# A change to a kernel

A Trainium2 kernel in Tile. Each change is traced through the code before it is run; then its result is given, and at the end why.

## The inputs

From the reference program:

~~~python
D_MODEL = 1024
BATCH = 1
SEQ = 1024
DEPTH = 1
MIX_WIDTH = D_MODEL
GDN_WIDTH = MIX_WIDTH // 2
GDN_HEAD_DIM = 64
GDN_HEADS = GDN_WIDTH // GDN_HEAD_DIM
GDN_CHUNK = 64
CONV_K = 5
SGU_WIDTH = MIX_WIDTH - GDN_WIDTH
SGU_GROUPS = 4
SGU_GROUP_DIM = SGU_WIDTH // SGU_GROUPS
SGU_CHUNK = 128
FF_DIM = 4 * D_MODEL
EPS = 1e-6
SPLIT_SIZES = (GDN_WIDTH, GDN_WIDTH, GDN_WIDTH, GDN_WIDTH,
               GDN_HEADS, GDN_HEADS, GDN_HEADS, GDN_HEADS,
               SGU_WIDTH, SGU_WIDTH)
SPLIT_POINTS = tuple(int(s) for s in np.cumsum(SPLIT_SIZES)[:-1])
IN_COLS = sum(SPLIT_SIZES)
kernel_name = "hybrid_gdn_sgu_encoder_block"
_first_inputs = setup_inputs
_narrow_inputs = setup_inputs
~~~

The reference program's inputs, by name, type and shape:

~~~text
x: float32 [1, 1024, 1024]
norm_mix: float32 [1, 1024]
w_in: float32 [1, 1024, 3104]
conv_w: float32 [1, 5, 1536]
a_log_fwd: float32 [1, 8]
dt_bias_fwd: float32 [1, 8]
a_log_bwd: float32 [1, 8]
dt_bias_bwd: float32 [1, 8]
gdn_norm: float32 [1, 64]
sgu_v_norm: float32 [1, 4, 128]
sgu_w: float32 [1, 4, 128, 128]
sgu_b: float32 [1, 4, 128]
sgu_out_norm: float32 [1, 4, 128]
w_out: float32 [1, 1024, 1024]
norm_ffn: float32 [1, 1024]
w_ff1: float32 [1, 1024, 4096]
w_ff2: float32 [1, 4096, 1024]
norm_final: float32 [1024]
~~~

## The kernel

This version passes the check below. Parts that the changes do not touch are left out, as marked.

~~~python
import math
from contextlib import ExitStack
import numpy as np
import concourse.bass as bass
import concourse.tile as tile
from concourse import mybir
from concourse._compat import with_exitstack
F32 = mybir.dt.float32
F32R = mybir.dt.float32r
I32 = mybir.dt.int32
AF = mybir.ActivationFunctionType
ALU = mybir.AluOpType
AX = mybir.AxisListType
PSUM = bass.MemoryType.PSUM
DRAM = bass.MemoryType.DRAM
P = 128
S = 1024
D = 1024
NT = D // P
NB = S // P
NH = 8
DH = 64
NPAIR = NH // 2
NF = 32
EPS = 1e-6
class Lane:
    def __init__(self, name=''):
        self.name = name
        self.q, self.cost, self.ready = [], None, 0.0
    def head(self):
        while self.q:
            gen, at = self.q[0]
            if self.cost is None:
                self.ready = max(self.ready, at)
                self.cost = next(gen, None)
            while callable(self.cost) and self.cost():
                self.cost = next(gen, None)
            if self.cost is not None:
                break
            self.q.pop(0)
        return self.cost
class Kern:
    AHEAD = 4.0
    URGENT = ("chunk0", "chunk1", "scan")
    BEHIND = ("main", "g0", "g1", "g2")
    def __init__(self, tc, ctx, a, out):
        self.tc, self.nc, self.ctx, self.a, self.out = tc, tc.nc, ctx, a, out
        self.t = dict(pe=0.0, dve=0.0, act=0.0, pool=0.0)
        self.end = 0.0
        self.after = None
        self.lanes = {k: Lane(k) for k in ("scan", "norm", "gate", "chunk0", "chunk1", "prep", "conv", "conv0", "conv1", "l0", "l1", "l2", "g0", "g1", "g2", "sgu", "sgo", "mix")}
    def side(self, lane, *gens):
        self.lanes[lane].q += [(g, self.end) for g in gens]
    def tick(self, cost, ready, chain=True):
        w, end = cost.split(), ready
        for e, c in zip(w[::2], w[1::2]):
            if e == "lat":
                end = ready = ready + float(c)
                continue
            self.t[e] = max(self.t[e], ready) + float(c)
            end = max(end, self.t[e] + 0.2)
            if chain or e == "pe":
                ready = self.t[e] + 0.2
        return end
    def step(self, lane, chain=True):
        self.end = lane.ready = self.tick(lane.cost, lane.ready, chain)
        gen = lane.q[0][0]
        with ExitStack() as st:
            if lane.name in self.URGENT:
                st.enter_context(self.tc.high_priority(offset=100))
            if self.after is not None and lane.name in self.BEHIND:
                st.enter_context(self.tc.issue_after(self.after.ins))
            lane.cost = next(gen, None)
        if lane.cost is None:
            lane.q.pop(0)
    def start(self, lane):
        e = lane.cost.split()[0]
        if e in ("pe", "lat"):
            return lane.ready
        return max(lane.ready if lane.ready > self.t[e] else 0.0, self.t[e] - self.AHEAD)
    def run(self, *main, until=lambda: False):
        m = Lane("main")
        m.q = [(g, 0.0) for g in main]
        while not until():
            if main and m.head() is None:
                return
            lanes = [l for l in self.lanes.values() if isinstance(l.head(), str)]
            go = next((l for l in lanes if self.start(l) <= self.t["pe"]), None)
            if go is None and isinstance(m.cost, str):
                m.ready = self.t["pe"]
                self.step(m, False)
                continue
            if go is None:
                if not lanes:
                    assert not main and not any(l.q for l in self.lanes.values())
                    return
                go = min(lanes, key=self.start)
                self.t["pe"] = max(self.t["pe"], self.start(go))
            self.step(go)
    def idle(self, *lanes):
        return lambda: not any(self.lanes[k].head() for k in lanes)
    def pool(self, name, bufs=1, ctx=None, **kw):
        return (ctx or self.ctx).enter_context(self.tc.tile_pool(name=name, bufs=bufs, **kw))
    def rsqrt(self, out, in_, scale=1.0, mul=1.0):
        nc = self.nc
        nc.gpsimd.tensor_scalar(in_, in_, scale / mul ** 2, EPS / mul ** 2, ALU.mult, ALU.add)
        nc.gpsimd.tensor_tensor(out, in_, self.mhalf.broadcast_to(list(out.shape)), ALU.pow)
    def mm3(self, ps, lh, ll, rh, rl, start, stop):
        mm = self.nc.tensor.matmul
        mm(ps, lh, rh, start=start, stop=False)
        mm(ps, lh, rl, start=False, stop=False)
        mm(ps, ll, rh, start=False, stop=stop)
    def load_w(self, src, raw, w, lo):
        nc = self.nc
        nc.sync.dma_start(raw, src)
        nc.scalar.copy(w[:, 0], raw)
        lo.tensor_tensor(w[:, 1], raw, w[:, 0].bitcast(F32), ALU.subtract)
        return w
    def load_in(self, src, shape):
        raw = self.rawp.tile([P] + shape, F32, tag="raw", name="raw")
        w = self.wp.tile([P, 2] + shape, F32R, tag="w", name="w")
        return self.load_w(src, raw, w, self.nc.gpsimd)
    def consts(self):
        nc, a = self.nc, self.a
        cp = self.cp = self.pool("const")
        c = self.c = cp.tile([P, 128 + 64 * 3], F32, name="cst")
        self.ident = c[:, 0:128]
        self.mask_a = c[:, 128:256].rearrange("p (r i) -> p r i", i=64)
        self.i64 = c[:, 256:320]
        sm = cp.tile([P, 8 + 60 + 4 + 8 + 4 + 1], F32, name="smallc")
        nc.sync.dma_start(sm, a["small"])
        self.nmix = sm[:, 0:8]
        self.convw = sm[:, 8:68].rearrange("p (c t) -> p c t", t=5)
        self.sgub = sm[:, 68:72]
        self.nffn = sm[:, 72:80]
        self.ogain = sm[:, 80:84]
        self.gdng = sm[:, 84:85]
        self.mhalf = cp.tile([P, 1], F32, name="mhalf")
        nc.vector.memset(self.mhalf, -0.5)
        gr = self.gr = cp.tile([P, 2, 16], F32, name="gater")
        self.alog, self.dtb = gr[:, 0], gr[:, 1]
        self.cg = cp.tile([P, 2, NPAIR, NB, 2], F32, name="cg")
        self.eg = cp.tile([P, 2, NPAIR, NB, 2], F32, name="eg")
        self.kd = cp.tile([P, 2, NPAIR, NB, 2], F32, name="kd")
        self.gl = cp.tile([P, NPAIR, NB, 2, 2], F32, name="gl")
        self.beta = cp.tile([P, 2, NPAIR, NB, 2], F32, name="beta")
        self.rstd = cp.tile([P, NB], F32, name="rstd")
    def late_consts(self):
        self.nc.sync.dma_start(self.c, self.a["cst"])
        self.nc.sync.dma_start(self.gr, self.a["gatep"].partition_broadcast(P))
    def load_x(self, dt, xp, raw):
        nc = self.nc
        h = xp.tile([P, S], F32R, name=f"xh{dt}")
        l = xp.tile([P, S], F32R, name=f"xl{dt}")
        g = self.nmix[:, dt:dt + 1]
        k = 2 if dt == 0 else 1
        for i in range(k):
            s = slice(i * S // k, (i + 1) * S // k)
            nc.sync.dma_start(raw[:, s], self.a["xT"][dt][:, s])
            nc.scalar.activation(h[:, s], raw[:, s], AF.Copy, scale=g)
            nc.vector.scalar_tensor_tensor(l[:, s], raw[:, s], g, h[:, s].bitcast(F32), ALU.mult, ALU.subtract)
        self.xh.append(h)
        self.xl.append(l)
    def tok_mm(self, ps, b, w, dts):
        tb = slice(b * P, (b + 1) * P)
        for dt in dts:
            wd = w[dt // 4]
            self.mm3(ps, self.xh[dt][:, tb], self.xl[dt][:, tb], wd[:, 0, dt % 4], wd[:, 1, dt % 4],
                     dt == 0, dt == NT - 1)
    def first(self, xp):
        nc, a, tkx, tkp = self.nc, self.a, self.tkx, self.tkp
        N = 288
        tmp = tkp.tile([P, 1024], F32, tag="V", name="tmp")
        sml = tkp.tile([P, 1024], F32, tag="VT", name="sml")
        ss = sml[:, 0:NB]
        acc = [self.psd() for _ in range(3)] + [self.psg() for _ in range(5)]
        two = [tkx.tile([P, 2, S], F32, tag=k, name="xraw") for k in ("n", "A")]
        one = lambda: self.rawp.tile([P, S], F32, tag="raw", name="xraw")
        w = []
        for dt in range(NT):
            if dt in (0, 1, 4, 7):
                k = 1 if dt in (0, 7) else 3
                pool, tag = {0: (self.wp, "w"), 1: (self.wp, "w"), 4: (tkx, "cm"), 7: (tkp, "tbd")}[dt]
                raw = self.cvp.tile([P, k, N], F32, tag="ca", name="raw", bufs=2)
                t = self.load_w(a["wz1"][:, dt:dt + k], raw, pool.tile([P, 2, k, N], F32R, tag=tag, name="w"), nc.gpsimd)
                w += [t[:, :, i] for i in range(k)]
            self.load_x(dt, xp, two[dt // 2 - 1][:, dt % 2] if 2 <= dt < 6 else one())
            if dt == 0:
                self.late_consts()
            for b in range(NB):
                tb = slice(b * P, (b + 1) * P)
                self.mm3(acc[b][:, :N], self.xh[dt][:, tb], self.xl[dt][:, tb], w[dt][:, 0], w[dt][:, 1],
                         dt == 0, dt == NT - 1)
        for b in range(NB):
            xr = (tkx, "tok") if b % 2 else (self.cvp, "cx")
            xr = xr[0].tile([P, D], F32, tag=xr[1], name="xtok", bufs=2)
            nc.sync.dma_start(xr, a["x"][b])
            nc.scalar.activation(xr, xr, AF.Square, accum_out=ss[:, b:b + 1])
        self.w0 = self.load_in(a["wqkv"][0], [NT, P])
        raw = tkp.tile([P, 3, N], F32, tag="nod", name="raw")
        for b in range(3):
            (nc.scalar.copy if b == 1 else nc.vector.tensor_copy)(raw[:, b], acc[b][:, :N])
            acc[b] = raw[:, b]
        self.rsqrt(self.rstd, ss, 1.0 / D)
        gt = tmp[:, 0:256].rearrange("p (b c) -> p b c", b=NB)
        for b in range(NB):
            nc.vector.tensor_scalar(gt[:, b], acc[b][:, 256:288], self.rstd[:, b:b + 1], None, ALU.mult)
            self.evac_z(acc[b], b, 1)
        return gt, tmp, sml
    def evac_z(self, ps, b, h):
        nc = self.nc
        if b % 4 == 0:
            self.zt = self.sgup.tile([P, 4, 256], F32, tag="uv", name="zt", bufs=2)
        nc.scalar.activation(self.zt[:, b % 4], ps[:, 0:256], AF.Silu, scale=self.rstd[:, b:b + 1])
        if b % 4 == 3:
            nc.sync.dma_start(self.z_d[b - 3:b + 1, :, h * 256:h * 256 + 256].rearrange("b t c -> t b c"), self.zt)
    def project(self):
        nc = self.nc
        late, self.taps, self.uv = [], set(), 2
        qkv = lambda p: [("q", p, j) for j in range(3)]
        items = []
        for c in "01z23abcd":
            items += qkv(int(c)) if c.isdigit() else [("z", 0, 0)] if c == "z" else [("s", "abcd".index(c), 0)]
        def load(kind, p, j):
            if kind == "q":
                return self.load_in(self.a["wqkv"][p * 3 + j], [NT, P])
            return [self.load_in(self.a["ws"][p, h] if kind == "s" else self.a["wz0"][h], [4, 256]) for h in range(2)]
        def flush(n):
            while len(late) > n:
                f, *args = late.pop(0)
                f(*args)
        w = self.w0
        for it, (kind, p, j) in enumerate(items):
            nxt = None
            if kind == "q":
                n = p * 3 + j - 2
                yield lambda: n < 0 or n in self.taps
                for h in range(2):
                    yield "pe 2.6" + (" act 1 pool 2.3" if h else "")
                    if h == 0:
                        x = self.cvp.tile([P, S + 4], F32, tag="cx", name="cx", bufs=2)
                        nc.gpsimd.memset(x[:, 0:2], 0.0)
                        nc.gpsimd.memset(x[:, S + 2:S + 4], 0.0)
                    else:
                        nxt = load(*items[it + 1])
                    ps = self.psd()
                    th = slice(h * 512, h * 512 + 512)
                    for dt in range(NT):
                        if dt == NT // 2:
                            yield "pe 2.6 dve .6"
                        self.mm3(ps, w[:, 0, dt], w[:, 1, dt], self.xh[dt][:, th], self.xl[dt][:, th],
                                 dt == 0, dt == NT - 1)
                    late.append((self.evac_qkv, ps, x, h, p, j))
                    flush(1)
            else:
                for h in range(2):
                    if kind == "s":
                        yield lambda: self.uv > 0
                    for i in range(4):
                        yield "pe 2.6 act .4" + (" act 1 pool 2.3" if h and i == 1 else "")
                        if i == 0 and kind == "s":
                            self.uv -= 1
                            uv = self.sgup.tile([P, 4, 256], F32, tag="uv", name="uv", bufs=2)
                        if h and i == 1 and it + 1 < len(items):
                            nxt = load(*items[it + 1])
                        ps = self.psd()
                        self.tok_mm(ps[:, :256], h * 4 + i, w, range(NT))
                        late.append((self.evac_sgu, ps, uv, i, p, h) if kind == "s" else (self.evac_z, ps, h * 4 + i, 0))
                        flush(1)
            w = nxt
        flush(0)
    def evac_qkv(self, ps, x, h, p, j):
        self.nc.vector.tensor_tensor(x[:, 2 + h * 512:514 + h * 512], ps, self.rrow[:, h * 512:h * 512 + 512],
                                     ALU.mult)
        if h == 1:
            self.side("conv", self.conv(p, j, x))
    def evac_sgu(self, ps, uv, i, g, h):
        b = h * 4 + i
        self.nc.scalar.activation(uv[:, i], ps[:, :256], AF.Gelu, scale=self.rstd[:, b:b + 1])
        if i == 3:
            self.side("sgu", self.sgu(g, h, uv))
    def gates(self, gt, tmp, sml):
        nc = self.nc
        n = [P, NB, 16]
        sums = self.tkp.tile([P, 4, P], F32, tag="lane", name="sums")
        nc.sync.dma_start(sums, self.a["sums"])
        carve = lambda i: tmp[:, 256 + i * 128:384 + i * 128]
        e, t, s, s2 = (carve(i).rearrange("p (b c) -> p b c", b=NB) for i in range(4))
        yield "pe .2 dve .2 lat 4"
        rst = self.psg()
        nc.tensor.transpose(rst[:NB, :P], self.rstd, self.ident)
        rsr = sml[:NB, 128:256]
        nc.vector.tensor_copy(rsr, rst[:NB, :P])
        nc.sync.dma_start(self.rs_d.rearrange("(b t) -> b t", t=P), rsr)
        nc.sync.dma_start(self.rrow, self.rs_d.partition_broadcast(P))
        yield "act 4"
        ba = self.beta
        for r in range(2):
            nc.scalar.activation(ba[:, r].rearrange("p q b t -> p b q t"),
                                 gt[:, :, r * 8:r * 8 + 8].rearrange("p b (q t) -> p b q t", t=2), AF.Sigmoid)
        ea = sml[:, 8:24]
        nc.scalar.activation(ea, self.alog, AF.Exp)
        nc.vector.tensor_tensor(t, gt[:, :, 16:32], self.dtb.unsqueeze(1).broadcast_to(n), ALU.add)
        nc.scalar.activation(e, t, AF.Abs)
        nc.scalar.activation(e, e, AF.Exp, scale=-1.0)
        yield "dve 5"
        nc.vector.tensor_scalar(s2, e, 2.0, None, ALU.add)
        nc.vector.reciprocal(s, s2)
        nc.vector.tensor_tensor(s, s, e, ALU.mult)
        nc.vector.tensor_tensor(s2, s, s, ALU.mult)
        nc.vector.tensor_scalar(e, s2, 1.0 / 17, 1.0 / 15, ALU.mult, ALU.add)
        nc.vector.tensor_tensor(e, e, s2, ALU.mult)
        for k in (13, 11, 9, 7, 5, 3):
            nc.vector.scalar_tensor_tensor(e, e, 1.0 / k, s2, ALU.add, ALU.mult)
        nc.vector.scalar_tensor_tensor(e, e, 1.0, s, ALU.add, ALU.mult)
        nc.vector.tensor_scalar(t, t, 0.0, None, ALU.max)
        nc.vector.scalar_tensor_tensor(t, e, 2.0, t, ALU.mult, ALU.add)
        nc.vector.scalar_tensor_tensor(t, t, -1.0, ea.unsqueeze(1).broadcast_to(n), ALU.mult, ALU.mult)
        yield "pe .6 dve .3"
        pc = self.psg()
        for r in range(2):
            g = t[:, :, r * 8:r * 8 + 8].rearrange("p b (q t) -> p q b t", t=2)
            nc.tensor.matmul(pc[:, r * 64:r * 64 + 64], sums[:, r], g, start=True, stop=True)
        for r in range(2):
            g = t[:, :, r * 8:r * 8 + 8].rearrange("p b (q t) -> p q b t", t=2)
            for c in range(2):
                nc.tensor.matmul(pc[:, 128 + (r * 2 + c) * 64:192 + (r * 2 + c) * 64], sums[:, 2 + c], g,
                                 start=True, stop=True)
        v = lambda x: x.rearrange("p r q b t -> p r (q b t)")
        w = pc[:, 0:128].rearrange("p (r k) -> p r k", r=2)
        nc.vector.tensor_copy(v(self.cg), w)
        tot = pc[:, 128:384].rearrange("p (r c k) -> p r c k", r=2, c=2)
        for c in range(2):
            h = slice(c * 64, c * 64 + 64)
            nc.vector.tensor_tensor(v(self.kd)[h], tot[h, :, c], v(self.cg)[h], ALU.subtract)
        for r in range(2):
            h = slice(r * 64, r * 64 + 64)
            nc.scalar.activation(self.gl[h].rearrange("p q b t c -> p (q b t) c"),
                                 tot[h, r].rearrange("p c k -> p k c"), AF.Exp)
        yield "pe .1 dve .4 lat 2"
        pt = self.psg()
        nc.tensor.transpose(pt[:, :P], self.cg.rearrange("p r q b t -> p (r q b t)"), self.ident)
        row = tmp[:, 768:896].rearrange("p (c i) -> p c i", c=2)
        nc.vector.tensor_copy(row, pt[:, :P].rearrange("p (c i) -> p c i", c=2))
        neg = tmp[:, 896:1024].rearrange("p (c i) -> p c i", c=2)
        nc.vector.tensor_scalar(neg[64:128], row[64:128], -1.0, None, ALU.mult)
        for c in range(2):
            for k, src in enumerate((row[0:64], neg[64:128], row[64:128])):
                nc.sync.dma_start(self.row_d[c, k], src[:, c])
        self.ncg = self.cp.tile([P, 2, NPAIR, NB, 2], F32, name="ncg")
        nc.vector.tensor_copy(self.ncg[:, 0], self.cg[:, 0])
        nc.vector.tensor_scalar(self.ncg[:, 1], self.cg[:, 1], -1.0, None, ALU.mult)
        nc.scalar.activation(v(self.eg), v(self.cg), AF.Exp)
        nc.scalar.activation(v(self.kd), v(self.kd), AF.Exp)
        self.side("prep", *(self.prep(p) for p in range(NPAIR)))
    def conv(self, p, j, x):
        nc = self.nc
        m = p * 3 + j - 2
        yield lambda: m < 0 or m in self.turned
        yield "act 1.1"
        acc = self.cvp.tile([P, S], F32, tag="ca", name="ca", bufs=2)
        cw = self.convw[:, p * 3 + j]
        nc.scalar.activation(acc, x[:, 0:S], AF.Copy, scale=cw[:, 0:1])
        for t in range(1, 5):
            yield "dve 1.2"
            nc.vector.scalar_tensor_tensor(acc, x[:, t:t + S], cw[:, t:t + 1], acc, ALU.mult, ALU.add)
        self.taps.add(p * 3 + j)
        yield "act 1.6"
        nc.scalar.activation(acc, acc, AF.Silu)
        self.side(f"conv{(p * 3 + j) % 2}", self.heads(p, j, acc))
    def heads(self, p, j, acc):
        nc, k = self.nc, p * 3 + j
        yield lambda: self.opened == k and (k < 2 or k - 2 in self.closed)
        if j < 2:
            n = self.cvp.tile([P, 2, 16], F32, tag="nrm", name="nrm", bufs=2)
        for h in range(2):
            yield "pe .5 act .5" + (" act .5 dve .6" if j < 2 else "")
            if h == 0:
                tok = self.tkx.tile([P, NB, P], F32, tag="tok", name="tok", bufs=2)
                self.opened += 1
            pt = self.psg()
            for b in range(4):
                nc.tensor.transpose(pt[:, b * P:(b + 1) * P], acc[:, (h * 4 + b) * P:(h * 4 + b + 1) * P], self.ident)
            tv = tok[:, h * 4:h * 4 + 4].rearrange("p b c -> p (b c)")
            nc.scalar.copy(tv, pt)
            if h:
                self.turned.add(p * 3 + j)
            if j < 2:
                nc.scalar.activation(pt, tv, AF.Square)
                nc.vector.tensor_reduce(n[:, 0, h * 8:h * 8 + 8], pt.rearrange("p (k d) -> p k d", d=DH), AX.X, ALU.add)
        if j < 2:
            yield "pool 3.3"
            self.rsqrt(n[:, 1], n[:, 0], mul=DH ** -0.5 if j == 0 else 1.0)
            yield "dve 1.1"
# ... lines 395 to 397 left out
        for h in range(2 if j < 2 else 0):
# ... lines 399 to 401 left out
            if self.cmp != p:
                self.cmp, self.cm = p, self.tkx.tile([P, 2, S], F32, tag="cm", name="cm")
# ... lines 404 to 409 left out
        if self.ready[p] == 3:
            self.side(f"chunk{p % 2}", self.stage1(p, self.cm))
    def prep(self, p):
        nc, tkp = self.nc, self.tkx
        b16 = lambda x: x.rearrange("p b t -> p (b t)").unsqueeze(2).broadcast_to([P, 16, 64])
        rows = slice(p * 16, p * 16 + 16)
        def load(v, k):
            for c in range(2):
                nc.sync.dma_start(v[c * 64:c * 64 + 64].rearrange("p u i -> p (u i)"),
                                  self.row_d[c, k, rows].rearrange("k i -> (k i)").partition_broadcast(64))
        def decay(v, part, m):
            yield "pool 1.9"
            nc.gpsimd.tensor_tensor(v, v, b16(part), ALU.subtract)
            yield "act 2.8"
            nc.scalar.activation(v, v, AF.Abs)
            nc.scalar.activation(v, v, AF.Exp, scale=-1.0)
            yield "pool 2.3"
            nc.gpsimd.tensor_tensor(v, v, self.mask_a[:, m].unsqueeze(1).broadcast_to([P, 16, 64]), ALU.mult)
        yield lambda: self.gram >= p
        yield "lat 4"
        A = tkp.tile([P, 32, 64], F32, tag="A", name="A")
# ... lines 431 to 434 left out
        n = tkp.tile([P, 32, 64], F32, tag="n", name="n")
# ... lines 436 to 440 left out
    def stage1(self, p, cm):
        nc, tkp = self.nc, self.tkp
        U = 32
# ... lines 444 to 465 left out
        X = tkp.tile([P, 32, 32], F32, tag="lane", name="lane")
# ... lines 467 to 472 left out
        nod = tkp.tile([P, U, 32], F32, tag="nod", name="nod")
# ... lines 474 to 476 left out
        bl = tkp.tile([P, 32], F32, tag="bl", name="bl")
        bu = tkp.tile([P, 2, 16], F32, tag="bu", name="bu")
# ... lines 479 to 481 left out
        for k in range(30, 0, -1):
            m = 31 - k
            yield f"dve {.12 + m * k / 480:.2f}"
            t = tkp.tile([P, 240], F32, tag="lt", name="lt")
# ... lines 486 to 493 left out
        V = tkp.tile([P, U, 32], F32, tag="V", name="V")
        VT = tkp.tile([P, U, 32], F32, tag="VT", name="VT")
# ... lines 496 to 498 left out
        yt = tkp.tile([P, U, 32], F32, tag="lane", name="yt")
# ... lines 500 to 511 left out
        T = self.tbd
# ... lines 513 to 530 left out
    def sgu_init(self):
        nc, sp = self.nc, self.sgup
        self.sgv = sp.tile([P, 512], F32, name="sgv")
        nc.sync.dma_start(self.sgv, self.a["sgug"].partition_broadcast(P))
        raw = self.rawp.tile([P, 4, P], F32, tag="raw", name="raw")
        self.sgw = self.load_w(self.a["sguw"], raw, sp.tile([P, 2, 4, P], F32R, name="sgw"), nc.gpsimd)
    def sgu(self, g, h, uv):
        nc, sp = self.nc, self.sgup
        gv, ws = self.sgv, self.sgw
        u, v = uv[:, :, 0:P], uv[:, :, P:2 * P]
        n4 = [P, 4, P]
        def scaled(x):
            yield "act .5 dve .6"
            sq = self.psg().rearrange("p (b c) -> p b c", c=P)
            nc.scalar.activation(sq, x, AF.Square)
            n = sp.tile([P, 2, 4], F32, tag="sn", name="sn", bufs=2)
            nc.vector.tensor_reduce(n[:, 0], sq, AX.X, ALU.add)
            yield "pool 1.2"
            self.rsqrt(n[:, 1], n[:, 0], 1.0 / P)
            yield "act .65"
            for b in range(4):
                nc.scalar.activation(x[:, b], x[:, b], AF.Copy, scale=n[:, 1, b:b + 1])
        def last(m):
            yield from scaled(m)
            nc.sync.dma_start(self.sg_d[h * 4:h * 4 + 4, :, g].rearrange("b t c -> t b c"), m)
        yield from scaled(v)
        yield "act .5 pool 1.2"
        vs = sp.tile([P, 2, 4, P], F32R, tag="vs", name="vs")
# ... lines 559 to 564 left out
        m = sp.tile(n4, F32, tag="sm", name="sm", bufs=2)
# ... lines 566 to 568 left out
        nc.vector.scalar_tensor_tensor(m, m, self.sgub[:, g:g + 1], u, ALU.add, ALU.mult)
        self.uv += 1
        self.side("sgo", last(m))
    def groups(self, p):
        for i, b in enumerate((0, 7, 1, 6, 2, 5, 3, 4)):
            self.side(f"l{(p * NB + i) % 3}", self.load_group(p, b, p * NB + i))
    def state(self, p):
        if p not in self.st:
            sp = self.scanp
            self.st[p] = dict(MT=sp.tile([P, NB, 2, P], F32, tag="MT", name="MT"),
                              Pst=sp.tile([P, NB, 2, 2, DH], F32, tag="Pst", name="Pst"),
                              QT=sp.tile([P, NB, 2, P], F32, tag="QT", name="QT"),
                              oacc=sp.tile([P, NB, P], F32, tag="oacc", name="oacc"), done=set())
        return self.st[p]
    def load_group(self, p, b, k):
        nc, gp = self.nc, self.groupp
        yield lambda: k == self.gi and (k < 3 or k - 3 in self.used) and (k < 4 or k - 4 in self.left) \
            and p in self.solved and (p < 2 or p - 2 in self.normed)
        yield "lat 4"
# ... lines 588 to 590 left out
        qk = gp.tile([P, 2, 2, DH], F32, tag="qk", name="qk", bufs=3)
        vke = gp.tile([P, 2, 3, DH], F32, tag="vke", name="vke", bufs=3)
# ... lines 593 to 601 left out
        qe = gp.tile([P, 2, 2, DH], F32, tag="qe", name="qe", bufs=4)
# ... lines 603 to 612 left out
        nc.gpsimd.tensor_tensor(mt, self.i64.unsqueeze(1).broadcast_to([P, 4, 64]),
                                self.gl[:, p, b].rearrange("p t c -> p (t c)").unsqueeze(2).broadcast_to([P, 4, 64]),
                                ALU.mult)
        self.side(f"g{k % 3}", self.group(p, b, k, st, Tr, Ar, Kr, vke, qe))
    def group(self, p, b, k, st, Tr, Ar, Kr, vke, qe):
        nc, gp = self.nc, self.groupp
        yield "pe .87 act .5"
        uw = gp.tile([P, 2, 2, P], F32, tag="uw", name="uw", bufs=3)
# ... lines 621 to 634 left out
        kw = gp.tile([P, 2, 2, DH], F32, tag="kw", name="kw", bufs=3)
# ... lines 636 to 653 left out
        st["done"].add(b)
        self.left.add(k)
    def scan(self, p):
        nc = self.nc
        NC = 2 * NB
        ready = lambda b: lambda: p in self.st and {b, NB - 1 - b} <= self.st[p]["done"]
        yield ready(0)
        yield "dve .4"
        sp, st = self.scanp, self.st[p]
        s = sp.tile([P, NC, 2, DH], F32, tag="S", name="S", bufs=1)
        st["S"] = s
        F, B = slice(0, 64), slice(64, 128)
        ch = lambda x, h, k: x[h, k // 2, k % 2]
        mt = lambda h, k, t: st["MT"][h, k // 2, t, (k % 2) * 64:(k % 2) * 64 + 64]
        nc.gpsimd.memset(s[F, 0], 0.0)
        nc.gpsimd.memset(s[B, NC - 1], 0.0)
        nc.vector.tensor_copy(s[F, 1], ch(st["Pst"], F, 0))
        nc.vector.tensor_copy(s[B, NC - 2], ch(st["Pst"], B, NC - 1))
        for k in range(1, NC - 1):
            j = NC - 1 - k
            yield ready(k // 2)
            yield "pe .3 dve .5"
            pm = self.pss()
            for t in range(2):
                nc.tensor.matmul(pm[F, t * 64:t * 64 + 64], mt(F, k, t), s[F, k, t], start=True, stop=True)
                self.after = nc.tensor.matmul(pm[B, t * 64:t * 64 + 64], mt(B, j, t), s[B, j, t], start=True, stop=True)
            pv = pm[:, 0:128].rearrange("p (t d) -> p t d", t=2)
            nc.vector.tensor_tensor(s[F, k + 1], pv[F], ch(st["Pst"], F, k), ALU.add)
            nc.vector.tensor_tensor(s[B, j - 1], pv[B], ch(st["Pst"], B, j), ALU.add)
        oa = st["oacc"]
        for g in range(2):
            yield "pe 1.4 dve .6"
            po = self.psg()
            for i in range(4):
                b = g * 4 + i
                for t in range(2):
                    for c in range(2):
                        nc.tensor.matmul(po[c * 64:c * 64 + 64, i * P + t * 64:i * P + t * 64 + 64],
                                         st["QT"][:, b, t, c * 64:c * 64 + 64], s[:, 2 * b + c, t],
                                         start=True, stop=True)
            ov = oa[:, g * 4:g * 4 + 4].rearrange("p b c -> p (b c)")
            nc.vector.tensor_tensor(ov, ov, po, ALU.add)
        self.side("norm", self.norm(p, oa))
    def norm(self, p, oa):
        nc, sp = self.nc, self.scanp
        yield "act .5 dve .6"
        z = sp.tile([P, NB, P], F32, tag="zp", name="zp", bufs=1)
        nc.sync.dma_start(z, self.z_d[:, :, p * P:(p + 1) * P].rearrange("b t c -> t b c"))
        n = sp.tile([P, 2, 16], F32, tag="on", name="on", bufs=1)
# ... lines 703 to 716 left out
    def to_cm(self, t, gain, *key):
        nc = self.nc
        yield lambda: self.mixes
        for h in range(2):
            yield "pe .5 act .5 dve .7"
            if h == 0:
                k = self.mixes.pop(0)
                m = self.mix[key] = self.mixp.tile([P, 2, S], F32R, tag=f"mix{k}", name="mix")
# ... lines 725 to 728 left out
                nc.tensor.transpose(pt[:, i * P:i * P + P], t[:, h * 4 + i], self.ident)
            nc.scalar.activation(m[:, 0, hs], pt, AF.Copy, scale=gain)
            nc.vector.scalar_tensor_tensor(m[:, 1, hs], pt, gain, m[:, 0, hs].bitcast(F32), ALU.mult, ALU.subtract)
        self.done.add(key)
    def mix_b(self, g, after=()):
        yield lambda: all(k in self.mix for k in after)
        yield lambda: self.mixes
        yield "lat 4"
        t = self.mixp.tile([P, NB, P], F32, tag="tmp", name="sgt")
        self.nc.sync.dma_start(t, self.sg_d[:, :, g].rearrange("b t c -> t b c"))
        yield from self.to_cm(t, self.ogain[:, g:g + 1], "B", g)
    def outproj(self, *rounds):
        nc, tkx, tkp = self.nc, self.tkx, self.tkp
        yield self.idle("conv", "conv0", "conv1", "chunk0", "chunk1")
        yield "lat .1"
        t = [tkx.tile([P, 2, D], F32, tag=k, name="x1") for k in ("cm", "n", "A")]
        self.x1 = [t[b // 2][:, b % 2] for b in range(6)] + [tkx.tile([P, D], F32, tag="tok", name="x1", bufs=2) for _ in range(2)]
        for b in range(NB):
            nc.sync.dma_start(self.x1[b], self.a["x"][b])
        raw = tkp.tile([P, 4, 512], F32, tag="tbd", name="raw")
        count = [0]
        def load(keys, h):
            ws = []
            for k, i in keys:
                c = count[0] % 4
                count[0] += 1
                w = tkp.tile([P, 2, 512], F32R, tag=("V", "VT", "lane", "nod")[c], name="wo")
                src = self.a["wo"][i + (4 if k == "B" else 0)][:, h * 512:h * 512 + 512]
                ws.append(self.load_w(src, raw[:, c], w, nc.vector))
            return ws
        todo = [(keys, h) for keys in rounds for h in range(2)]
        w = load(*todo[0])
        for it, (keys, h) in enumerate(todo):
            hs = slice(h * 512, h * 512 + 512)
            yield lambda: all(k in self.done for k in keys)
            mix = [self.mix[k] for k in keys]
            for b in range(NB):
                yield "pe 1.28 dve .6" + (" act 1 dve 1.2" if b == 3 else "")
                if b == 3 and it + 1 < len(todo):
                    nxt = load(*todo[it + 1])
                tb = slice(b * P, (b + 1) * P)
                ps = self.psd()
                for i in range(len(keys)):
                    self.mm3(ps, mix[i][:, 0, tb], mix[i][:, 1, tb], w[i][:, 0], w[i][:, 1],
                             i == 0, i == len(keys) - 1)
                nc.vector.tensor_tensor(self.x1[b][:, hs], ps, self.x1[b][:, hs], ALU.add)
            w = nxt
            if h:
                self.mixes += [self.slot[k] for k in keys]
    def phase3(self):
        nc, a, x1 = self.nc, self.a, self.x1
        with ExitStack() as ctx:
            xp = self.pool("xf", 1, ctx, reuse_waits="tile")
            wp = self.pool("wf", 1, ctx, reuse_waits="tile")
            ps = self.pool("ps3", 1, ctx, space=PSUM)
            ps1 = lambda: ps.tile([P, 512], F32, tag="f1", name="psf1", bufs=4)
            ps2 = lambda: ps.tile([P, 512], F32, tag="f2", name="psf2", bufs=4)
            ss = xp.tile([P, 2, NB], F32, name="ss2")
            r4 = xp.tile([P, NB], F32, name="r4")
            scr = lambda: wp.tile([P, D], F32, tag="scr", name="scr", bufs=1)
            for h in range(2):
                bs = slice(h * 4, h * 4 + 4)
                for b in range(h * 4, h * 4 + 4):
                    nc.scalar.activation(scr(), x1[b], AF.Square, accum_out=ss[:, 0, b:b + 1])
                self.rsqrt(ss[:, 1, bs], ss[:, 0, bs], 1.0 / D)
                nc.vector.tensor_tensor(r4[:, bs], ss[:, 1, bs], ss[:, 1, bs], ALU.mult)
            xh = [xp.tile([P, S], F32R, name=f"fh{dt}") for dt in range(NT)]
            xl = [xp.tile([P, S], F32R, name=f"fl{dt}") for dt in range(NT)]
            for h in range(2):
                hs = slice(h * 512, h * 512 + 512)
                for dt in range(NT):
                    pt = ps1()
                    for i in range(4):
                        nc.tensor.transpose(pt[:, i * P:i * P + P], x1[h * 4 + i][:, dt * P:(dt + 1) * P], self.ident)
                    g = self.nffn[:, dt:dt + 1]
                    nc.scalar.activation(xh[dt][:, hs], pt, AF.Copy, scale=g)
                    nc.vector.scalar_tensor_tensor(xl[dt][:, hs], pt, g, xh[dt][:, hs].bitcast(F32), ALU.mult,
                                                   ALU.subtract)
            CH = 4
            for c in range(NF // CH):
                ff = []
                for i in range(CH):
                    ft = c * CH + i
                    w = self.load_w(a["w1"][ft].rearrange("p t f -> p (t f)"), wp.tile([P, D], F32, tag="raw", name="raw", bufs=2),
                                    wp.tile([P, 2, D], F32R, tag="w1", name="w1", bufs=2), nc.vector)
                    f = wp.tile([P, 2, S], F32R, tag="ff", name="ff", bufs=5)
                    for h in range(2):
                        hs = slice(h * 512, h * 512 + 512)
                        pf = ps1()
                        for dt in range(NT):
                            ds = slice(dt * P, (dt + 1) * P)
                            self.mm3(pf, w[:, 0, ds], w[:, 1, ds], xh[dt][:, hs], xl[dt][:, hs], dt == 0, dt == NT - 1)
                        r = wp.tile([P, 512], F32, tag="relu", name="relu", bufs=2)
                        nc.scalar.activation(r, pf, AF.Relu)
                        nc.vector.tensor_tensor(r, r, r, ALU.mult)
                        nc.scalar.copy(f[:, 0, hs], r)
                        nc.vector.tensor_tensor(f[:, 1, hs], r, f[:, 0, hs].bitcast(F32), ALU.subtract)
                    ff.append(f)
                for n in range(2):
                    ns = slice(n * 512, n * 512 + 512)
                    w2 = [self.load_w(a["w2"][c * CH + i][:, ns], wp.tile([P, 512], F32, tag="raw", name="raw", bufs=2),
                                      wp.tile([P, 2, 512], F32R, tag="w2", name="w2", bufs=5), nc.vector)
                          for i in range(CH)]
                    for b in range(NB):
                        tb = slice(b * P, (b + 1) * P)
                        pf = ps2()
                        for i in range(CH):
                            self.mm3(pf, ff[i][:, 0, tb], ff[i][:, 1, tb], w2[i][:, 0], w2[i][:, 1], i == 0, i == CH - 1)
                        nc.vector.scalar_tensor_tensor(x1[b][:, ns], pf, r4[:, b:b + 1], x1[b][:, ns], ALU.mult,
                                                       ALU.add)
            nf = wp.tile([P, D], F32, tag="nf", name="nf", bufs=1)
            nc.sync.dma_start(nf, a["nfin"].partition_broadcast(P))
            fs = xp.tile([P, 2, NB], F32, name="fs")
            for b in range(NB):
                nc.scalar.activation(scr(), x1[b], AF.Square, accum_out=fs[:, 0, b:b + 1])
                self.rsqrt(fs[:, 1, b:b + 1], fs[:, 0, b:b + 1], 1.0 / D)
                nc.vector.scalar_tensor_tensor(x1[b], x1[b], fs[:, 1, b:b + 1], nf, ALU.mult, ALU.mult)
                nc.sync.dma_start(self.out[b], x1[b])
    def scratch(self):
        dp = self.pool("scratch", 1, space=DRAM)
        self.z_d = dp.tile([NB, P, 512], F32, name="z_d")
        self.rs_d = dp.tile([S], F32, name="rs_d")
        self.row_d = dp.tile([2, 3, 64, 64], F32, name="row_d")
        self.tok_d = dp.tile([NPAIR, 3, P, NB * P], F32, name="tok_d")
        self.a_d = dp.tile([NPAIR, P, 32 * 64], F32, name="a_d")
        self.t_d = dp.tile([NPAIR, P, 32 * 64], F32, name="t_d")
        self.sg_d = dp.tile([NB, P, 4, P], F32, name="sg_d")
    def build(self):
        nc, a = self.nc, self.a
        self.scratch()
        self.consts()
        pctx, left, side, right = ExitStack(), ExitStack(), ExitStack(), ExitStack()
        ps = self.pool("ps", 1, pctx, space=PSUM)
        ring = ["d", "d", "s"]
        def psd():
            ring.append(ring.pop(0))
            return ps.tile([P, 512], F32, tag=ring[-1], name="psd", bufs=2 if ring[-1] == "d" else 1)
        self.psd = psd
        self.psg = lambda: ps.tile([P, 512], F32, tag="g", name="psg", bufs=5)
        self.pss = lambda: ps.tile([P, 512], F32, tag="s", name="pss", bufs=1)
        L, R = dict(reuse_waits="tile"), dict(side="right", reuse_waits="tile")
        xp = self.pool("xg", 1, right, **R)
        self.rrow = self.pool("rowp", 1, right, **R).tile([P, S], F32, name="rrow")
        self.rawp = self.pool("rawp", 2, right, **R)
        self.wp = self.pool("wp", 3, right, **R)
        self.tkx = self.pool("tkx", 1, **L)
        self.tkp = self.pool("tkp", 1, left, **L)
        self.cvp = self.pool("cvp", 1, side, **L)
        self.sgup = self.pool("sgup", 1, side, **L)
        self.xh, self.xl = [], []
        self.merged, self.gram, self.nfree, self.nA, self.solved, self.turned, self.opened, self.closed, self.cmp, self.ready = 0, 0, 0, {}, set(), set(), 0, set(), -1, [0] * NPAIR
        self.side("gate", self.gates(*self.first(xp)))
        self.sgu_init()
        self.tbd = self.tkp.tile([P, 32, 64], F32, tag="tbd", name="tbd")
        nc.gpsimd.memset(self.tbd, 0.0)
        self.t.update(dve=2.0, act=4.0, pool=3.0)
        self.run(self.project())
        right.close()
        right = ExitStack()
        ring[:] = ["d"]
        self.st, self.mix, self.slot, self.mixes, self.done, self.normed = {}, {}, {}, [], set(), set()
        self.groupp = gp = self.pool("groupp", 2, right, **R)
        self.scanp = self.pool("scanp", 2, right, **R)
        self.ring, self.gi, self.used, self.left = [], 0, set(), set()
        for nm, k in (("Tr", 3), ("Ar", 3), ("Kr", 3)):
            self.ring.append([gp.tile([P, 2, 2, P], F32, name=f"{nm}{i}", bufs=1) for i in range(k)])
        for i in range(3):
            for x in self.ring:
                nc.vector.memset(x[i], 0.0)
        for p in range(NPAIR):
            self.groups(p)
            self.side("scan", self.scan(p))
        self.run(until=self.idle("conv", "conv0", "conv1", "sgu", "sgo"))
        side.close()
        self.mixp = self.pool("mixp", 1, left, **L)
        self.mixes += range(4)
        self.side("mix", self.mix_b(0), self.mix_b(1), self.mix_b(2, [("A", 1)]), self.mix_b(3))
        A = lambda *p: [("A", i) for i in p]
        B = lambda *g: [("B", i) for i in g]
        self.run(self.outproj(B(0, 1), A(0, 1), B(2, 3), A(2, 3)))
        self.after = None
        right.close()
        left.close()
        pctx.close()
        self.phase3()
@with_exitstack
def block_kernel(ctx, tc, a, out):
    Kern(tc, ctx, a, out).build()
def constants():
    i = np.arange(P)
    same = (i[:, None] // 64) == (i[None, :] // 64)
    f = np.float32
    j, k = i[:, None] % 64, np.arange(64)[None, :]
    pre = (same & (i[:, None] <= i[None, :])).astype(f)
    suf = (same & (i[:, None] >= i[None, :])).astype(f)
    h0 = np.repeat((i[:, None] < 64).astype(f), P, 1)
    return np.ascontiguousarray(np.concatenate([
        np.eye(P, dtype=f), (j <= k).astype(f), (j >= k).astype(f), (j == k).astype(f)], 1)), \
        np.ascontiguousarray(np.stack([pre, suf, h0, 1 - h0], 1))
def layouts(i):
    A = {k: np.asarray(v) for k, v in i.items()}
    c = np.ascontiguousarray
    x = A["x"][0]
    w = A["w_in"][0]
    r = dict(zip(("cst", "sums"), constants()))
    r["x"] = c(x.reshape(NB, P, D))
    r["xT"] = c(x.T.reshape(NT, P, S))
    dtile = lambda m, n: c(m.reshape(n, NT // n, P, -1).transpose(0, 2, 1, 3))
    r["wz0"] = dtile(w[:, 1536:1792], 2)
    r["wz1"] = dtile(w[:, 1792:2080], 1)[0]
    r["wqkv"] = c(np.stack([dtile(w[:, j * 512 + p * P:j * 512 + (p + 1) * P], 1)[0]
                            for p in range(NPAIR) for j in range(3)]))
    su, sv = w[:, 2080:2592], w[:, 2592:3104]
    r["ws"] = c(np.stack([dtile(np.concatenate([su[:, g * P:(g + 1) * P], sv[:, g * P:(g + 1) * P]], 1), 2)
                          for g in range(4)]))
    cw = A["conv_w"][0].reshape(5, 3, NPAIR, P).transpose(3, 2, 1, 0).reshape(P, 60)
    og = A["sgu_out_norm"][0].T
    r["small"] = c(np.concatenate([
        A["norm_mix"][0].reshape(NT, P).T, cw, A["sgu_b"][0].T, A["norm_ffn"][0].reshape(NT, P).T, og,
        np.tile(A["gdn_norm"][0], 2)[:, None]], 1))
    r["gatep"] = c(np.stack([np.concatenate([A["a_log_fwd"][0], A["a_log_bwd"][0]]),
                             np.concatenate([A["dt_bias_fwd"][0], A["dt_bias_bwd"][0]])]))
    r["sgug"] = c(A["sgu_v_norm"][0].reshape(-1))
    r["sguw"] = c(A["sgu_w"][0].transpose(2, 0, 1))
    r["wo"] = c(A["w_out"][0].reshape(NT, P, D))
    r["w1"] = c(A["w_ff1"][0].reshape(NT, P, NF, P).transpose(2, 1, 0, 3))
    r["w2"] = c(A["w_ff2"][0].reshape(NF, P, D))
    r["nfin"] = c(A["norm_final"])
    return r
def kernel(**inputs):
    import concourse.bacc as bacc
    from concourse.bass_utils import run_bass_kernel_spmd
    nc = bacc.Bacc("TRN2", target_bir_lowering=False, num_devices=1)
    arrays, a = {}, {}
    for name, v in layouts(inputs).items():
        arrays[f"in_{name}"] = v
        a[name] = nc.dram_tensor(f"in_{name}", v.shape, F32, kind="ExternalInput").ap()
    out = nc.dram_tensor("out", (NB, P, D), F32, kind="ExternalOutput").ap()
    with tile.TileContext(nc, schedule_with_timeline_sim=True) as tc:
        block_kernel(tc, a, out)
    r = run_bass_kernel_spmd(nc, [arrays], core_ids=[0])
    return r.results[0]["out"].reshape(1, S, D)
~~~

## The check

Each version is built for the chip and then run in the instruction-level simulator with its race detector on. The run must end, and the outputs must be finite and agree with the reference within bounds. A version can fail by a data race, a semaphore race, a deadlock, NaN or inf, wrong values, a read of memory that it has not written, or a refusal by the build. The simulator fills memory that was never written with NaN and refuses most reads of bytes that still belong to an earlier tile. Tile gives a tile its slot at its first write; tiles of one tag take their slots in the order in which the code first writes them, while other ready work may be reordered; a deadlock over slots is found when the kernel is built.

## Change 1, to the kernel above

~~~diff
--- before.py
+++ after.py
@@ -210,13 +210,13 @@
     def evac_z(self, ps, b, h):
         nc = self.nc
         if b % 4 == 0:
-            self.zt = self.sgup.tile([P, 4, 256], F32, tag="uv", name="zt", bufs=2)
+            self.zt = self.sgup.tile([P, 4, 256], F32, tag="uv", name="zt", bufs=3)
         nc.scalar.activation(self.zt[:, b % 4], ps[:, 0:256], AF.Silu, scale=self.rstd[:, b:b + 1])
         if b % 4 == 3:
             nc.sync.dma_start(self.z_d[b - 3:b + 1, :, h * 256:h * 256 + 256].rearrange("b t c -> t b c"), self.zt)
     def project(self):
         nc = self.nc
-        late, self.taps, self.uv = [], set(), 2
+        late, self.taps, self.uv = [], set(), 3
         qkv = lambda p: [("q", p, j) for j in range(3)]
         items = []
         for c in "01z23abcd":
@@ -260,7 +260,7 @@
                         yield "pe 2.6 act .4" + (" act 1 pool 2.3" if h and i == 1 else "")
                         if i == 0 and kind == "s":
                             self.uv -= 1
-                            uv = self.sgup.tile([P, 4, 256], F32, tag="uv", name="uv", bufs=2)
+                            uv = self.sgup.tile([P, 4, 256], F32, tag="uv", name="uv", bufs=3)
                         if h and i == 1 and it + 1 < len(items):
                             nxt = load(*items[it + 1])
                         ps = self.psd()
~~~

### Trace

1. Hunk by hunk.
- Hunk 1: `zt` in `evac_z`, pool `sgup`, tag `uv`, `bufs` 2 to 3. The tile is 4·256·4 = 4096 B per partition.
- Hunk 2: the counter `self.uv` starts at 3. It gates the "s" items of `project`.
- Hunk 3: `uv` in `project`, same pool and tag, `bufs` 2 to 3.
No shape, index, PSUM tag or engine changes. `sgup` grows by 4096 B per partition.

2. Question: can the counter and the slots disagree? `yield lambda: self.uv > 0` precedes each half and `self.uv -= 1` runs at its `i == 0`. `sgu` does `self.uv += 1` after its printed last use of `u`, in `scalar_tensor_tensor(m, m, ..., u, ...)`. First trips: 3→2→1→0, and a fourth half is held until one `sgu` returns a slot. At most three `uv` tiles are outstanding against three slots, and both calls on the tag name 3. The counter matches.

3. Question: does a `zt` upset the rotation? `zt` tiles hold four blocks each: two from `first` and two from the "z" item. Each is released after its DMA to `z_d`, which waits for no later `uv`. The "z" item precedes "a" to "d", and `flush(1)` evacuates the last z block at the second block of item "a". That block's `zt` already had its first write at `b % 4 == 0`. No cycle forms over this tag.

4. Question: does a third `sgu` in flight exhaust `vs` (one slot) or `sm` (two)? All these generators queue on the one lane `sgu` and run one after another. The lane serialises them; the deeper `uv` only lets evacuations run ahead. Parts of `sgu` are left out, but its printed tile order is unchanged.

5. Space in the first phase, bytes per partition, with padding to 32 B.
- `const`: 1280 + 352 + 32 + 128 + six of 512 (`cg`, `eg`, `kd`, `gl`, `beta`, `ncg`) + 32 = 4896.
- `tkx`: `n` 8192, `A` 8192, `cm` 8192, `tok` 2·4096; 32768.
- `tkp`: `V`, `VT`, `lane`, `nod` 4·4096, `tbd` 8192, `bl` 128, `bu` 128, `lt` 960; 25792.
- `cvp`: `ca` 8192, `cx` 2·4128 = 8256, `nrm` 256; 16704.
- `sgup` now: `uv` 12288, `sgv` 2048, `sgw` 4096, `sn` 64, `vs` 4096, `sm` 4096; 26688 (22592 before).
Left side: 106848. Right side: `xg` 65536, `rowp` 4096, `rawp` 8192, `wp` 24576; 102400. Sum 209248. The Trainium skill's SBUF page gives 224 KiB active less 16 KiB of descriptor scratch, about 208 KiB, or 212992 B. This phase fits with about 3600 B left.

6. The second phase: `right.close()` ends the first right-hand pools, then `groupp` and `scanp` open on the right. `side.close()`, which ends `cvp` and `sgup`, comes only after `self.run(until=self.idle(...))`. All of them therefore coexist.
- `groupp`: `qk` 3072, `vke` 4608, `qe` 4096, `uw` 6144, `kw` 3072, and `Tr`/`Ar`/`Kr` 9·2048 = 18432; 39424.
- `scanp`: `MT`, `Pst`, `QT` at 2·8192 each = 49152, `oacc` 8192, `S` 8192, `zp` 4096, `on` 128; 69760.
Right side 109184. With the left 106848 the sum is 216032, which is 3040 B over 212992.

7. Check against the passing code: with `uv` at two slots the left is 102752 and the sum 211936, which fits with 1056 B. The count agrees with a version that builds, and the margin is smaller than the added 4096 B. Tiles in left-out lines could only raise the sum.

8. Question: could the last `scanp` tags come into being after `side.close()`? `zp` and `on` (4224 B) appear first in `norm`, and leaving them out would give 211808. However, `tkp` gains tags such as `lt` long after `cvp` and `sgup` opened beside it, so a pool's extent covers every tag it ever holds. `scanp` is one pool opened before `side.close()`, so its full extent stands beside `sgup`. How pools are sized is not stated outright; this is the residual doubt.

9. After `side.close()`, `mixp` takes 4·8192 + 4096 = 36864 against 43392 freed, so later phases are not tighter.

10. Weighing: the counter, the slot rotation and the serial lane hold. The space of the second phase does not: 216032 B against about 212992 B, independent of any schedule and met before anything runs. The forecast is that the build refuses the kernel for want of SBUF space.

Verdict before the run: the build refuses it (chance of passing: 6 in 100).

### Result

The version was refused by the build.

~~~text
ValueError: Not enough space for pool "scanp" with 68.125 kb per partition, max_allocated=0 in MemoryType.SB. There was 65 kb per partition left
  Pool allocated at kernel.py:103
  line 968, in kernel: block_kernel(tc, a, out)
~~~

## Trying a fix

Steps 6 and 10 found this. The message's 68.125 kb is step 6's 69760 B for `scanp`; 65 kb left is 66560 B, so 3200 B are missing. The repair ends `cvp` and `sgup` before `scanp` opens, keeping three `uv` slots.

~~~diff
--- before.py
+++ after.py
@@ -888,4 +888,6 @@
         ring[:] = ["d"]
         self.st, self.mix, self.slot, self.mixes, self.done, self.normed = {}, {}, {}, [], set(), set()
+        self.run(until=self.idle("conv", "conv0", "conv1", "sgu", "sgo"))
+        side.close()
         self.groupp = gp = self.pool("groupp", 2, right, **R)
         self.scanp = self.pool("scanp", 2, right, **R)
@@ -899,6 +901,4 @@
             self.groups(p)
             self.side("scan", self.scan(p))
-        self.run(until=self.idle("conv", "conv0", "conv1", "sgu", "sgo"))
-        side.close()
         self.mixp = self.pool("mixp", 1, left, **L)
         self.mixes += range(4)
~~~

When `scanp` opens, 43392 B of `cvp` and `sgup` are free; later `mixp` needs 36864 B, so about 209500 B stand against about 212800 B. The conv, chunk and sgu generators already run inside `project` before any group exists, so draining them first should meet no closed gate. The remaining risk is the new emission order of `psg` tiles, or a left-out gate that waits for a group; both look unlikely. Chance of passing: 87 in 100.

The patched version passed the check.

The run confirms that ending `cvp` and `sgup` before `scanp` opens removes the shortage with three `uv` slots kept; the patched version was not run on a chip. The patch cures the fault for the check. It gives up the overlap of groups and scans with the remaining conv and sgu work. Delaying `scanp` alone, with `load_group` held until then, is another place to mend, untested. The forecast's doubt about left-out gates did not come true.

## Why change 1 failed

The deciding rule is that pools open together must fit together, each at its full extent over all its tags; the pool order in `build` and the refusal give it. With `uv` at two slots, 69 KiB would have been left where `scanp` opens, 896 B more than it needs. That margin protected the kernel before the change, and the added 4096 B exceed it.

On a chip. The build refuses this version, so no program exists and nothing reaches a chip.

The trace in hindsight. The forecast of a refusal was right, and step 6 decided it. Its "3040 B over" is 3200 B by the message, and step 7's "fits with 1056 B" is 896 B. The 160 B between them are not placed by the printed lines; left-out tiles or a smaller limit could account for them.

Step 3 is false in "at the second block of item "a"": in "01z23abcd" pair 2 follows "z", so `flush(1)` evacuates the last z block at the first half of pair 2's first item.

Step 8's doubt is settled: the size in the message includes `zp` and `on`, first made in `norm`. Step 4 is too wide where it puts `sm` under the serial lane: `self.side("sgo", last(m))` hands each `sm` tile to lane `sgo`, which lane `sgu` does not serialise. The refused build did not test this; the patched version passed with three `uv` slots. Steps 4 and 7 leaned partly on left-out lines; the conclusion of step 7 stayed compatible with the message.

To carry over. When `bufs` is raised in a pool, sum every pool still open when each later pool opens, including pools of the next phase that open before the grown one is closed, and count each at its full extent over all its tags.
